# A change to a kernel

A Trainium2 kernel in raw Bass. Each change is traced through the code before it is run; then its result is given, and at the end why.

## The inputs

From the reference program:

~~~python
D_MODEL = 1024
BATCH = 1
SEQ = 512
DEPTH = 2
A_HEADS = 4
A_DK = 128
A_DV = 128
A_KD = A_HEADS * A_DK
A_WIDTH = A_HEADS * A_DV
A_CHUNK = 64
B_Q_HEADS = 8
B_KV_HEADS = 2
B_HEAD_DIM = 64
B_WIDTH = B_Q_HEADS * B_HEAD_DIM
B_KV_WIDTH = B_KV_HEADS * B_HEAD_DIM
WINDOW = 128
ROPE_DIM = B_HEAD_DIM // 4
ROPE_THETA = 500000.0
AB_IN_WIDTH = 2 * A_KD + 2 * A_WIDTH + B_WIDTH + 2 * B_KV_WIDTH
AB_OUT_WIDTH = A_WIDTH + B_WIDTH
POOL_WINDOWS = (2, 4, 8, 16)
POOL_GROUPS = 4
POOL_GROUP = D_MODEL // POOL_GROUPS
D_FF = 2816
CONV_WIDTH = 3
N_EVEN = (DEPTH + 1) // 2
N_ODD = DEPTH // 2
ALPHA = (2.0 * DEPTH) ** 0.25
BETA = (8.0 * DEPTH) ** -0.25
LN_EPS = 1e-5
RMS_EPS = 1e-6
F32 = jnp.float32
GRID_W = 64
CTX_LEN = 256
N_EVEN_2 = (DEPTH + 1) // 2
N_ODD_2 = DEPTH // 2
EPS = 1e-6
RWKV_HEAD = 64
RWKV_HEADS = (3 * D_MODEL // 4) // RWKV_HEAD
RWKV_W = RWKV_HEADS * RWKV_HEAD
LORA_W = 64
LORA_A = 64
FOUR_GROUPS = 4
FOUR_W = D_MODEL - RWKV_W
MIX_W = RWKV_W + FOUR_W
def setup_inputs(seed=0):
    out = dict(first_inputs(seed))
    for name, value in second_inputs(seed + 1).items():
        if name != "x":
            out[name + "_2"] = value
    return out
def setup_inputs(seed=0):
    import zlib
    import numpy as np
    out = dict(_drawn_inputs(seed))
    spreads = {}
    factors = {'hgrn_norm_g': 8.0,
     'attn_sinks': 8.0,
     'pool_scale': 8.0,
     'ffn_conv_b': 7.052,
     'ev_w2_2': 5.269,
     'ev_lnx_b_2': 4.407}
    for name, (base, spread) in spreads.items():
        noise = np.random.default_rng([zlib.crc32(name.encode()), seed]).standard_normal(out[name].shape)
        drawn = base * np.exp(spread * noise) if base else spread * noise
        out[name] = __import__('jax').numpy.asarray(drawn.astype(out[name].dtype))
    for name, factor in factors.items():
        out[name] = (out[name] * factor).astype(out[name].dtype)
    return out
~~~

## The kernel

This version passes the check below. Parts that the changes do not touch are left out, as marked.

~~~python
from contextlib import ExitStack
import math
import numpy as np
import concourse.bass as bass
from concourse import mybir
F32 = mybir.dt.float32
I32 = mybir.dt.int32
ALU = mybir.AluOpType
ACT = mybir.ActivationFunctionType
AX = mybir.AxisListType
P = 128
D = 1024
DT = D // P
T = 512
# ... lines 15 to 65 left out
def constants():
# ... lines 67 to 103 left out
    c0, c1, cr = (np.concatenate([np.asarray(t[n], np.float32) for n, _ in group], 1) for group in (CONSTS, FIRST_CONSTS, RW_CONSTS))
# ... lines 105 to 116 left out
    c2 = np.concatenate([np.asarray(q[n], np.float32) for n, _ in CONSTS2], 1)
# ... lines 118 to 126 left out
    c3 = np.concatenate([np.asarray(f[n], np.float32) for n, _ in DFT], 1)
    return c0, c1, cr, c2, c3
DEEP = ((0, 4), (4, 4), (8, 3))
DOWN = [(0, 0), (0, 1), (0, 2), (0, 3), (1, 0), (1, 1), (2, 0), (2, 1), (1, 2), (1, 3), (2, 2), (2, 3)]
ND = len(DOWN)
PE, DVE, ACTE, POOL = "pe_done", "dve_done", "act_done", "pool_done"
# ... lines 133 to 137 left out
class Core:
# ... lines 139 to 144 left out
        self.ps = ctx.enter_context(nc.psum_tensor("ps", [P, 8, 512], F32))
# ... lines 146 to 160 left out
    def when(self, *event):
        key, value = self.known.get(event, (PE, 1))
        assert value > 0, event
        return self.sems[key], value
# ... lines 165 to 173 left out
    def slab(self, name, i):
        return self.slabs.index((name, i))
    def slot(self, g):
        size = SLOT if g < self.second else SLOT2
        return self.ring[:, g % NSLOT * size:(g % NSLOT + 1) * size]
    def slab_view(self, name, i, kt, width):
        return self.slot(self.slab(name, i))[:, 0:kt * width].rearrange("p (k n) -> p k n", k=kt)
# ... lines 181 to 192 left out
def slab_order():
    out = [("ab_in", i) for i in range(7)] + [("ab_out", i) for i in range(4)]
    down = lambda l: [(f"w_down{l}_{h}", q) for h, q in DOWN]
    out += [("w_up0", i) for i in range(FT)] + down(0) + [("pool_w", 0)]
    out += [("w_up1", i) for i in range(FT)] + down(1)
    out += [("ev_in", i) for i in range(15)] + [("ev_out", i) for i in range(4)]
    return out + [("od_in", i) for i in range(16)] + [("od_out", i) for i in range(4)]
# ... lines 200 to 214 left out
def slabs_sp(k):
# ... lines 216 to 225 left out
    for g, (name, i) in enumerate(k.slabs):
# ... lines 227 to 229 left out
        sp.dma_start(k.slot(g)[:, 0:src.shape[1]], src).then_inc(*k.lands(f"ring_full{g % NSLOT}", "slab", g))
# ... lines 231 to 265 left out
def dense_dve(k, name, n_tiles, splits, evac, first=0, deep=None):
    v, nb = k.nc.vector, len(splits)
    deep = deep or 8 // nb
    for n in range(n_tiles):
        v.wait_ge(*k.when("mm", name, first, n))
        evac(n, [k.ps[:, (n % deep) * nb + b, 0:tn] for b, (_, tn) in enumerate(splits)])\
# ... lines 272 to 393 left out
def rows_dve(k, st, name, gate, sq, between, bank=lambda n: n % 4):
# ... lines 395 to 473 left out
        if n in (2, 4):
            less_mean_dve(k, st, order[n + 2] // 2)
            v.wait_ge(*k.now(DVE))
        normal_dve(k, st, kk)
        if extra and n == 3:
            extra(k, 0)
def shifted_norm_act(k, st):
    a = k.nc.scalar
    a.wait_ge(*k.when(st, "mean"))
    a.activation(k.ln_rs[:], k.ln_mu[:], ACT.Square).then_inc(*k.says(ACTE, st, "mean square"))
    a.wait_ge(*k.when(st, "spread"))
    rstd_act(k, k.ln_rs[:], k.ln_rs[:], 1.0, LN_EPS, st, "rstd")
def norm_kept_act(k, st, order):
    a = k.nc.scalar
    ga, ba = k.sc[:, 1, :], k.sc[:, 2, :]
    for kk in order:
        a.wait_ge(*k.when(st, "normal", kk))
        a.activation(k.XA[:, kk, :], k.R[:, kk, :], ACT.Identity, bias=ba[:, kk:kk + 1], scale=ga[:, kk:kk + 1])\
            .then_inc(*k.says(ACTE, st, "x", kk))
def norm_out_act(k, st, order):
    a = k.nc.scalar
    ga, ba, gh, bh = (k.sc[:, j, :] for j in range(1, 5))
    for kk in order:
        a.wait_ge(*k.when(st, "normal", kk))
        a.activation(k.H[:, kk, 0:T], k.R[:, kk, :], ACT.Identity, bias=bh[:, kk:kk + 1], scale=gh[:, kk:kk + 1])\
            .then_inc(*k.says(ACTE, st, "h", kk))
    for kk in order:
        a.activation(k.XA[:, kk, :], k.R[:, kk, :], ACT.Identity, bias=ba[:, kk:kk + 1], scale=ga[:, kk:kk + 1])\
            .then_inc(*k.says(ACTE, st, "x", kk))
def left_blocks(k, l, n):
    wv = k.slab_view(f"w_up{l}", n, DT, 2 * P).rearrange("p (i e) (m n) -> p i e m n", e=2, m=2)
    return {(m, e): wv[:, :, e, m, :] for m in range(2) for e in range(2)}
def right_block(k, e, s, i0=0, i1=4):
    return k.H[:, 2 * i0 + e:2 * i1:2, s * HALF:(s + 1) * HALF]
HALF = T // 2
PRODUCT_AT = {1: (0, 0), 2: (0, 1), 6: (1, 0), 5: (1, 1), 3: (2, 0), 7: (2, 1), 4: (3, 0)}
def product(k, n, j):
    bank, s = PRODUCT_AT[j]
    return k.ps[:, 4 * (n % 2) + bank, s * HALF:(s + 1) * HALF]
def left_sums_dve(k, l, n):
    v, A, S = k.nc.vector, left_blocks(k, l, n), k.LS[n % 2]
    v.wait_ge(*k.when("slab", k.slab(f"w_up{l}", n)))
    if n >= 2:
        v.wait_ge(*k.when("products", l, n - 2, 3))
    elif n == 1:
        v.wait_ge(*k.when(("norm", l, 0), "x", DT - 1))
    v.tensor_tensor(S[:, 2, :, :], A[0, 0], A[1, 0], ALU.subtract).then_inc(*k.says(DVE))
    settled(k, v.tensor_tensor(S[:, 0, :, :], A[1, 0], A[1, 1], ALU.add))
    settled(k, v.tensor_tensor(S[:, 1, :, :], S[:, 0, :, :], A[0, 0], ALU.subtract))
    v.tensor_tensor(S[:, 3, :, :], A[0, 1], S[:, 1, :, :], ALU.subtract).then_inc(*k.says(DVE, "left sums", l, n))
def right_sums_dve(k, l, h):
    v, R = k.nc.vector, k.RS4
    v.wait_ge(*k.when(("norm", l, 0), "h", 4 * h + 3))
    B = {(e, s): right_block(k, e, s, 2 * h, 2 * h + 2) for e in range(2) for s in range(2)}
    t1, t2, t3, t4 = (R[:, j, 2 * h:2 * h + 2, :] for j in range(4))
    v.tensor_tensor(t3, B[1, 1], B[0, 1], ALU.subtract).then_inc(*k.says(DVE))
# ... lines 530 to 535 stand in the diff
        return pe.matmul(product(k, n, j), lhsT[:, i, :], rhs[:, i, :], start=(i == 0), stop=(i == 3))
    for n in range(FT):
        g = k.slab(f"w_up{l}", n)
        A, S, R = left_blocks(k, l, n), k.LS[n % 2], k.RS4
        B = {(e, s): right_block(k, e, s) for e in range(2) for s in range(2)}
        first = ((1, A[0, 0], B[0, 0]), (2, A[0, 1], B[1, 0]))
        middle = ((6, S[:, 1, :, :], R[:, 1, :, :]), (5, S[:, 0, :, :], R[:, 0, :, :]))
        third = (3, S[:, 3, :, :], B[1, 1])
        late = ((7, S[:, 2, :, :], R[:, 2, :, :]), (4, A[1, 1], R[:, 3, :, :]))
        pe.wait_ge(*k.when("slab", g))
# ... lines 546 to 551 stand in the diff
                times(n, *first[0], i)
                pe.wait_ge(*k.when(st, "h", 2 * i + 1))
                times(n, *third, i)
            for i in range(4):
                mm = times(n, *first[1], i)
            mm.then_inc(*k.says(PE, "products", l, n, 0))
            for h in range(2):
                pe.wait_ge(*k.when("right sums", l, h))
                for j, terms in ((0, middle[0]), (2, late[0]), (3, late[1])):
                    for i in range(2 * h, 2 * h + 2):
                        mm = times(n, *terms, i)
                    if h and j:
                        mm.then_inc(*k.says(PE, "products", l, n, j))
            for i in range(4):
                mm = times(n, *middle[1], i)
            mm.then_inc(*k.says(PE, "products", l, n, 1))
            k.mark(PE, "slab used", g)
            continue
        for terms in first:
            for i in range(4):
                mm = times(n, *terms, i)
        mm.then_inc(*k.says(PE, "products", l, n, 0))
        pe.wait_ge(*k.when("left sums", l, n))
        for terms in middle:
            for i in range(4):
                mm = times(n, *terms, i)
        mm.then_inc(*k.says(PE, "products", l, n, 1))
        for terms in (third, late[0]):
            for i in range(4):
                mm = times(n, *terms, i)
        mm.then_inc(*k.says(PE, "products", l, n, 2))
        for i in range(4):
            mm = times(n, *late[1], i)
        mm.then_inc(*k.says(PE, "products", l, n, 3))
        k.mark(PE, "slab used", g)
def ffn_act(k, l):
    a = k.nc.scalar
    if l == 0:
        a.wait_ge(*k.when("c2 rows"))
        a.activation(k.c2_rows[:], k.c2_rows[:], ACT.Silu).then_inc(*k.says(ACTE, "c2"))
    for n in range(FT):
        C = k.C[:, n % 2, :]
        a.wait_ge(*k.when("products", l, n, 0))
        a.wait_ge(*(k.when("ffn v", l, n - 2) if n >= 2 else k.when(("norm", l, 0), "x", DT - 1)))
        a.copy(k.P1[:, n % 2, :], product(k, n, 1)).then_inc(*k.says(ACTE, "first product", l, n))
        a.wait_ge(*k.when("ffn u", l, n))
        if n >= 2:
            a.wait_ge(*k.when("ffn g", l, n - 2))
        a.activation(C, k.U[:, n % 2, 2:T + 2], ACT.Identity, bias=k.p(f"conv{l}", 4 * n + 3, 1), scale=k.p(f"conv{l}", 4 * n + 2, 1))\
            .then_inc(*k.says(ACTE, "ffn tap", l, n))
        a.wait_ge(*k.when("ffn conv", l, n))
        a.activation(C, C, ACT.Silu).then_inc(*k.says(ACTE, "ffn silu", l, n))
def ffn_dve(k, l):
    v = k.nc.vector
    v.memset(k.U[:, :, 0:2], 0.0).then_inc(*k.says(DVE, "ffn pad", l))
    for h in range(2):
        right_sums_dve(k, l, h)
    for n in range(FT):
# ... lines 610 to 621 left out
        v.tensor_tensor(U[:, HALF + 2:T + 2], X[:, 1, :], p(3), ALU.add).then_inc(*k.says(DVE, "ffn u", l, n))
# ... lines 623 to 625 left out
        v.tensor_tensor(V[:, HALF:T], X[:, 2, :], p(5), ALU.add).then_inc(*k.says(DVE, "ffn v", l, n))
        v.wait_ge(*k.when("ffn tap", l, n))
        settled(k, v.scalar_tensor_tensor(C, U[:, 1:T + 1], w(1), C, ALU.mult, ALU.add))
        v.scalar_tensor_tensor(C, U[:, 0:T], w(0), C, ALU.mult, ALU.add).then_inc(*k.says(DVE, "ffn conv", l, n))
# ... lines 630 to 633 left out
        v.wait_ge(*k.when("ffn silu", l, n))
        v.tensor_tensor(k.G[:, n, :], C, V[:], ALU.mult).then_inc(*k.says(DVE, "ffn g", l, n))
# ... lines 636 to 643 left out
def down_left(k, l, it):
    h, q = DOWN[it]
    ni = down_pairs(it)[1]
    name = f"w_down{l}_{h}"
    wv = k.slab_view(name, q, 2 * ni, 2 * P).rearrange("p (i e) (m n) -> p i e m n", e=2, m=2)
    A = {(m, e): wv[:, :, e, m, :] for m in range(2) for e in range(2)}
    room = k.slot(k.slab(name, q))[:, 16 * P:(16 + ni) * P].rearrange("p (i n) -> p i n", n=P)
    D = k.DL[it % 2]
    return A, {1: D[:, 0, 0:ni, :], 2: D[:, 1, 0:ni, :], 3: A[1, 0], 4: room}
def down_left_pool(k, l, it):
    g, (h, q) = k.nc.gpsimd, DOWN[it]
    A, S = down_left(k, l, it)
    g.wait_ge(*k.when("slab", k.slab(f"w_down{l}_{h}", q)))
    if it:
        g.wait_ge(*(k.when("down products", l, it - 2, 3) if it >= 2 else k.when("products", l, FT - 1, 3)))
# ... lines 659 to 663 left out
    g.tensor_tensor(S[4], A[0, 1], S[2], ALU.subtract).then_inc(*k.says(POOL, "down left", l, it))
def first_right_pool(k, l):
    g = k.nc.gpsimd
    B, R = down_right(k, 0)
    g.wait_ge(*k.when("ffn g", l, 7))
    g.tensor_tensor(R[1], B[0, 1], B[0, 0], ALU.subtract).then_inc(*k.says(POOL))
    g.wait_ge(*k.now(POOL))
    g.tensor_tensor(R[2], B[1, 1], R[1], ALU.subtract).then_inc(*k.says(POOL))
    g.tensor_tensor(R[3], B[1, 1], B[0, 1], ALU.subtract).then_inc(*k.says(POOL))
    g.wait_ge(*k.now(POOL))
    g.tensor_tensor(R[4], B[1, 0], R[2], ALU.subtract).then_inc(*k.says(POOL, "down right", l, 0))
def down_right_dve(k, l, h, j):
    v = k.nc.vector
    B, R = down_right(k, DOWN.index((h, 0)))
    if j == 0:
        if h == 1:
            v.wait_ge(*k.when("products", l, FT - 1, 3))
        else:
            v.wait_ge(*k.when("down products", l, 3, 3))
        v.tensor_tensor(R[1], B[0, 1], B[0, 0], ALU.subtract).then_inc(*k.says(DVE))
        v.wait_ge(*k.now(DVE))
    if j == 1:
        v.tensor_tensor(R[2], B[1, 1], R[1], ALU.subtract).then_inc(*k.says(DVE))
    if j == 2:
        v.tensor_tensor(R[3], B[1, 1], B[0, 1], ALU.subtract).then_inc(*k.says(DVE))
        v.wait_ge(*k.now(DVE))
    if j == 3:
        v.tensor_tensor(R[4], B[1, 0], R[2], ALU.subtract).then_inc(*k.says(DVE, "down right", l, h))
def ffn_down_pe(k, l):
    pe, st, ones, sq = k.nc.tensor, ("norm", l, 1), k.c("ones"), k.down_sq
    for it, (h, q) in enumerate(DOWN):
        g, ni = k.slab(f"w_down{l}_{h}", q), down_pairs(it)[1]
        A, S = down_left(k, l, it)
        B, R = down_right(k, it)
        steps = (((A[0, 0], B[0, 0], 1), (A[0, 1], B[1, 0], 2)), ((S[2], R[2], 6), (S[1], R[1], 5)), ((S[4], B[1, 1], 3), (S[3], R[3], 7)), ((A[1, 1], R[4], 4),))
        pe.wait_ge(*k.when("slab", g))
        pe.wait_ge(*k.when("ffn g", l, (7, 15, FT - 1)[h]))
        pe.wait_ge(*(k.when("down done", l, it - 2) if it >= 2 else k.when("ffn v", l, FT - 2 + it)))
        for e, terms in enumerate(steps):
            if e == 1:
                pe.wait_ge(*k.when("down left", l, it))
                pe.wait_ge(*k.when("down right", l, h))
            if e == 2 and l == 1 and it == 2:
                pe.wait_ge(*k.when("down done", l, 1))
                context_sum_pe(k)
            if e == 3 and l == 1 and it == 3:
                pe.wait_ge(*k.when("context rstd"))
            if e == 3 and it == 8:
                pe.wait_ge(*k.when(st, "half"))
                for j in range(2):
                    mm = pe.matmul(k.ps[:, DOWN_C, :], ones, sq[:, j, :], start=(j == 0), stop=(j == 1))
                mm.then_inc(*k.says(PE, st, "half sum"))
            if e == 3 and it == 9:
                pe.wait_ge(*k.when(st, "half mean"))
                if l == 0:
                    pe.wait_ge(*k.when("down done", l, 8))
                    bias_sum_pe(k)
            if e == 3 and it == 10 and l == 0:
                pe.wait_ge(*k.when("bias read"))
            if e == 3 and it == ND - 1:
# ... lines 724 to 729 stand in the diff
            for left, right, j in terms:
                for i in range(ni):
                    mm = pe.matmul(product(k, it, j), left[:, i, :], right[:, i, :], start=(i == 0), stop=(i == ni - 1))
            mm.then_inc(*k.says(PE, "down products", l, it, e))
        k.mark(PE, "slab used", g)
    for n in (6, 7):
        pe.wait_ge(*k.when("down tile", l, n))
        mm = pe.matmul(k.ps[:, DOWN_MEAN, :], ones, k.R[:, n, :], start=False, stop=(n == 7))
        if n == 7:
            mm.then_inc(*k.says(PE, st, "sum"))
        pe.wait_ge(*k.when(st, "square", n))
        mm = pe.matmul(k.ps[:, DOWN_SQUARE, :], ones, sq[:, n, :], start=False, stop=(n == 7))
        if n == 7:
            mm.then_inc(*k.says(PE, st, "variance"))
def down_act(k, l, late=None):
    a, st, sq, R = k.nc.scalar, ("norm", l, 1), k.down_sq, k.R
    for it in range(ND):
        a.wait_ge(*k.when("down products", l, it, 0))
        if it >= 2:
            a.wait_ge(*k.when("down first used", l, it - 2))
        a.copy(k.DP[:, it % 2, :], product(k, it, 1)).then_inc(*k.says(ACTE, "down first", l, it))
        if l == 1 and it == 0:
            context_squares_act(k)
        if l == 1 and it == 2:
            context_rstd_act(k)
        if l == 1 and it == 4:
            context_h_act(k)
        if it == 9:
            for j in range(2):
                a.wait_ge(*k.when(st, "shifted", j))
                a.activation(sq[:, pair(j), :], R[:, pair(j), :], ACT.Square).then_inc(*k.says(ACTE, st, "square", j))
    a.wait_ge(*k.when("down tile", l, 5))
    a.activation(sq[:, 4:6, :], R[:, 4:6, :], ACT.Square).then_inc(*k.says(ACTE, st, "square", 5))
    for n in (6, 7):
        if late and n == 7:
            late(k)
        a.wait_ge(*k.when("down tile", l, n))
        a.activation(sq[:, n, :], R[:, n, :], ACT.Square).then_inc(*k.says(ACTE, st, "square", n))
def down_evac_dve(k, l, it, middle=None):
    v, gate, (h, q) = k.nc.vector, k.MOD[l][:, 40:48, 0], DOWN[it]
    t0, t1 = 2 * q, 2 * q + 1
    g0, g1 = gate[:, t0:t0 + 1], gate[:, t1:t1 + 1]
    R, X = k.R, k.down_sq[:, 7, :].rearrange("p (a t) -> p a t", a=2)
    base = R if h else k.XA
    halves = lambda x: x.rearrange("p (a t) -> p a t", a=2)
    at = 4 * (it % 2)
    seconds = flat(k.ps[:, at:at + 3, :]).rearrange("p (a t) -> p a t", t=HALF)[:, 1:5:3, :]
    first = k.DP[:, it % 2, :]
    v.wait_ge(*k.when("down first", l, it))
    v.scalar_tensor_tensor(R[:, t0, 0:HALF], first, g0, base[:, t0, 0:HALF], ALU.mult, ALU.add).then_inc(*k.says(DVE))
    v.wait_ge(*k.when("down products", l, it, 1))
    settled(k, v.tensor_tensor(X[:, 0, :], first, product(k, it, 6), ALU.add), "down first used", l, it)
    settled(k, v.tensor_tensor(X[:, 1, :], X[:, 0, :], product(k, it, 5), ALU.add))
    settled(k, v.scalar_tensor_tensor(R[:, t0, HALF:T], X[:, 1, :], g0, base[:, t0, HALF:T], ALU.mult, ALU.add))
    if middle:
        middle()
    v.wait_ge(*k.when("down products", l, it, 2))
    v.scalar_tensor_tensor(halves(R[:, t0, :]), seconds, g0, halves(R[:, t0, :]), ALU.mult, ALU.add).then_inc(*k.says(DVE, "down tile", l, t0, h))
    if h == 2:
        k.mark(DVE, "down tile", l, t0)
    settled(k, v.scalar_tensor_tensor(halves(R[:, t1, :]), X, g1, halves(base[:, t1, :]), ALU.mult, ALU.add))
    settled(k, v.scalar_tensor_tensor(halves(R[:, t1, :]), over_two(product(k, it, 7)), g1, halves(R[:, t1, :]), ALU.mult, ALU.add))
    v.wait_ge(*k.when("down products", l, it, 3))
    v.scalar_tensor_tensor(R[:, t1, 0:HALF], product(k, it, 4), g1, R[:, t1, 0:HALF], ALU.mult, ALU.add).then_inc(*k.says(DVE, "down done", l, it))
    if h == 2:
        k.mark(DVE, "down tile", l, t1)
# ... lines 796 to 844 left out
def ab_tile_pe(k, tile, bank, depth=range(DT)):
# ... lines 846 to 1043 left out
        rows, bank = slice(64 * r, 64 * r + 64), 4 + 2 * r
# ... lines 1045 to 1050 left out
    S = k.SM[b % 2]
# ... lines 1052 to 1057 left out
        bank = 4 + 2 * r
# ... lines 1059 to 1066 left out
        rows, bank = slice(64 * r, 64 * r + 64), 4 + 2 * r
# ... lines 1068 to 1076 left out
    S = k.SM[b % 2]
# ... lines 1078 to 1096 left out
    S, st = k.SM[b % 2], k.stats[:, b % 2, :, :]
# ... lines 1098 to 1115 left out
        bank = 4 + 2 * r
# ... lines 1117 to 1123 left out
        rows, bank = slice(64 * r, 64 * r + 64), 4 + 2 * r
# ... lines 1125 to 1238 left out
    for j, bank in enumerate((0, 1, 4, 5)):
# ... lines 1240 to 1427 left out
def pool_weights_act(k):
    a, gh = k.nc.scalar, k.sc[:, 3, :]
    wv = k.slab_view("pool_w", 0, DT, 2 * P)
    a.wait_ge(*k.when("slab", k.slab("pool_w", 0)))
# ... lines 1432 to 1458 left out
    settled(k, v.tensor_tensor(src[:, :, PAD + 1:], h[:, :, 1:], h[:, :, 0:T - 1], ALU.add))
    while n < w:
        settled(k, v.tensor_tensor(dst[:, :, PAD:], src[:, :, PAD:], src[:, :, PAD - n:PAD - n + T], ALU.add))
        src, dst = dst, src
        n *= 2
    fix = k.f("pool_fix", g * 16, 16).unsqueeze(1).broadcast_to([P, 2, 16])
    settled(k, v.tensor_tensor(src[:, :, PAD:PAD + 16], src[:, :, PAD:PAD + 16], fix, ALU.mult))
    v.scalar_tensor_tensor(k.pooled[:, pair(g), :], src[:, :, PAD:], 1.0 / w, h, ALU.mult, ALU.subtract).then_inc(*k.says(DVE, "pooled", g))
def pads_pool(k):
    g = k.nc.gpsimd
    g.wait_ge(*k.when(("norm", 0, 1), "variance"))
    for x in (k.pool_a, k.pool_b):
        g.memset(x[:, :, 0:PAD], 0.0).then_inc(*k.says(POOL))
    k.mark(POOL, "pads")
    g.wait_ge(*k.now(POOL))
def pool_dve(k):
    v, st, rows = k.nc.vector, ("norm", 1, 0), ROWS["pool"]
    v.wait_ge(*k.when("pads"))
    pg = k.sc[:, 5, :]
    for n in range(DT):
        for g in ((3,), (), (2,), (), (1,), (), (), ())[n]:
            pooled_dve(k, g)
        r = rows[n]
        v.wait_ge(*k.when("mm", "pool", 0, n))
        v.wait_ge(*k.when(("norm", 0, 1), "x", r))
        v.scalar_tensor_tensor(k.R[:, r, :], k.ps[:, n % 4, :], pg[:, r:r + 1], k.XA[:, r, :], ALU.mult, ALU.add)\
            .then_inc(*k.says(DVE, "evac", "pool", 0, n))
        if n == 5:
            v.wait_ge(*k.now(DVE))
            v.tensor_tensor(k.pool_a[:, 0, 0:T], k.R[:, 4, :], k.R[:, 5, :], ALU.add).then_inc(*k.says(DVE, "pool sum"))
            v.wait_ge(*k.when(st, "square", 5))
            v.tensor_tensor(k.pool_b[:, 0, 0:T], k.pool_sq[:, 4, :], k.pool_sq[:, 5, :], ALU.add).then_inc(*k.says(DVE, "pool square sum"))
    k.mark(DVE, "pool rows")
    norm_scalars_dve(k, 1, 0)
    left_sums_dve(k, 1, 0)
    shifted_norm_dve(k, st)
def pool_act(k):
    a, st, rows = k.nc.scalar, ("norm", 1, 0), ROWS["pool"]
    for n, r in enumerate(rows):
        a.wait_ge(*k.when("evac", "pool", 0, n))
        a.activation(k.pool_sq[:, r, :], k.R[:, r, :], ACT.Square).then_inc(*k.says(ACTE, st, "square", n))
    shifted_norm_act(k, st)
def pool_sums_pe(k, n):
    pe, st, r, ones = k.nc.tensor, ("norm", 1, 0), ROWS["pool"][n], k.c("ones")
    pe.wait_ge(*k.when("evac", "pool", 0, n))
    mm = pe.matmul(k.ps[:, MEAN_BANK, :], ones, k.R[:, r, :], start=(n == 0), stop=(n == DT - 1))
    if n == DT - 1:
        mm.then_inc(*k.says(PE, st, "sum"))
    pe.wait_ge(*k.when(st, "square", n))
    mm = pe.matmul(k.ps[:, SQUARE_BANK, :], ones, k.pool_sq[:, r, :], start=(n == 0), stop=(n == DT - 1))
    if n == DT - 1:
        mm.then_inc(*k.says(PE, st, "variance"))
def pool_pe(k):
    pe, g, rows, ones = k.nc.tensor, k.slab("pool_w", 0), ROWS["pool"], k.c("ones")
    wv = k.slab_view("pool_w", 0, DT, 2 * P)
    pe.wait_ge(*k.when("slab", g))
# ... lines 1515 to 1520 stand in the diff
        for kk in range(2):
            mm = pe.matmul(k.ps[:, n % 4, :], wv[:, 2 * j + kk, a * P:(a + 1) * P], k.pooled[:, 2 * j + kk, :], start=(kk == 0), stop=(kk == 1))
        mm.then_inc(*k.says(PE, "mm", "pool", 0, n))
        if n in (3, 5):
            for m in (n - 3, n - 2):
                pool_sums_pe(k, m)
    k.mark(PE, "slab used", g)
    pe.wait_ge(*k.when("pool sum"))
    pe.matmul(k.ps[:, MEAN_BANK, :], ones, k.pool_a[:, 0, 0:T], start=False, stop=False)
    pe.wait_ge(*k.when("pool square sum"))
    pe.matmul(k.ps[:, SQUARE_BANK, :], ones, k.pool_b[:, 0, 0:T], start=False, stop=False)
    for n in (6, 7):
        pool_sums_pe(k, n)
def context_in_act(k):
    k.nc.scalar.wait_ge(*k.when("products", 1, FT - 2, 3))
    k.nc.scalar.dma_start(k.XC[:], k.dram["ctx"]).then_inc(*k.lands("ctx_in0", "ctx", 0))
def context_squares_act(k):
    a = k.nc.scalar
    a.wait_ge(*k.when("ctx", 0))
    a.wait_ge(*k.when("ffn g", 1, FT - 1))
    for j in range(2):
        hs = slice(4 * j, 4 * j + 4)
        a.activation(k.xsq[:, hs, :], k.XC[:, hs, :], ACT.Square).then_inc(*k.says(ACTE, "context square", j))
def context_squares_dve(k):
    v, x = k.nc.vector, k.xsq
    v.wait_ge(*k.when("context square", 1))
    settled(k, v.tensor_tensor(x[:, 0:4, :], x[:, 0:4, :], x[:, 4:8, :], ALU.add))
    settled(k, v.tensor_tensor(x[:, 0:2, :], x[:, 0:2, :], x[:, 2:4, :], ALU.add))
    v.tensor_tensor(x[:, 0, :], x[:, 0, :], x[:, 1, :], ALU.add).then_inc(*k.says(DVE, "context squares"))
def context_sum_pe(k):
    pe = k.nc.tensor
    pe.wait_ge(*k.when("context squares"))
    pe.matmul(k.ps[:, DOWN_C, 0:TC], k.c("ones"), k.xsq[:, 0, :], start=True, stop=True).then_inc(*k.says(PE, "context sum"))
def context_rstd_act(k):
    k.nc.scalar.wait_ge(*k.when("context sum"))
    rstd_act(k, k.xsq[:, 4, :], k.ps[:, DOWN_C, 0:TC], 1.0 / D, EPS, "context rstd")
def context_norm_dve(k):
    v = k.nc.vector
    pre_scalars_dve(k, 0, 1)
    v.wait_ge(*k.when("context rstd"))
    for j in range(2):
        hs = slice(4 * j, 4 * j + 4)
        v.tensor_tensor(k.H[:, hs, 0:TC], k.XC[:, hs, :], over_two(k.xsq[:, 4, :], 4), ALU.mult).then_inc(*k.says(DVE, "context normal", j))
def context_h_act(k):
    a = k.nc.scalar
    for kk in range(DT):
        a.wait_ge(*k.when("context normal", kk // 4))
        h = k.H[:, kk, 0:TC]
        a.activation(h, h, ACT.Identity, bias=k.MOD2[0][:, kk, 1:2], scale=k.sc[:, 7, kk:kk + 1]).then_inc(*k.says(ACTE, "context h", kk))
def pre_scalars_dve(k, layer, n):
    v, sc = k.nc.vector, k.sc[:, 6 + n, :]
    settled(k, v.tensor_scalar(sc, k.MOD2[layer][:, 8:16, n], 1.0, None, ALU.add))
    settled(k, v.tensor_tensor(sc, sc, k.p("norm_pre", layer * 8, 8), ALU.mult))
PRE_BANK = 3
def pre_norm_dve(k, layer, X):
    v, st = k.nc.vector, ("pre", layer)
# ... lines 1577 to 1579 left out
def pre_norm_act(k, layer):
    a, st = k.nc.scalar, ("pre", layer)
# ... lines 1582 to 1587 left out
def pre_sum_pe(k, layer, kk):
    pe, st = k.nc.tensor, ("pre", layer)
# ... lines 1590 to 1593 left out
def last_norm_act(k):
    a, st = k.nc.scalar, ("norm", 1, 1)
    g, b = k.p("ln_g", 24, 8), k.p("ln_b", 24, 8)
    for kk in range(DT):
        a.wait_ge(*k.when(st, "normal", kk))
        a.activation(k.sq[:, kk, :], k.R[:, kk, :], ACT.Square, bias=b[:, kk:kk + 1], scale=g[:, kk:kk + 1]).then_inc(*k.says(ACTE, "pre0 square", kk))
        k.mark(ACTE, ("pre", 0), "square", kk)
# ... lines 1601 to 1629 left out
def out_rstd_act(k, st, parts, bank=OUT_BANK):
# ... lines 1631 to 1649 left out
def early_out_pe(k):
    pe = k.nc.tensor
    pe.wait_ge(*k.when("slab", k.slab("ev_out", 0)))
    pe.wait_ge(*k.when("head done", RT - 3))
    pe.wait_ge(*k.when("fourier gated", 1))
    pe.wait_ge(*k.when("by token", RT - 1, 5))
    for b in (1, 0):
        even_out_part_pe(k, 0, b, EARLY_DEPTH, True, True, 4 + b).then_inc(*k.says(PE, "early out", b))
def early_out_act(k):
    a = k.nc.scalar
    for b in (1, 0):
        t0, tn = ALL[b]
        a.wait_ge(*k.when("early out", b))
        a.copy(k.EO[:, t0:t0 + tn], k.ps[:, 4 + b, 0:tn]).then_inc(*k.says(ACTE, "early out kept", b))
def early_out_back_pe(k, b):
    t0, tn = ALL[b]
    k.nc.tensor.wait_ge(*k.when("early out kept", b))
    k.nc.tensor.matmul(k.ps[:, b, 0:tn], k.c("ident"), k.EO[:, t0:t0 + tn], start=True, stop=False)
    even_out_part_pe(k, 0, b, (RT - 2,), False, False)
def even_out_part_pe(k, n, b, depth, start, stop, bank=None):
    g, (t0, tn) = n // 2, ALL[b]
    wv = k.slab_view("ev_out", g, DT, 2 * P)
    bank = 2 * (n % 2) + b if bank is None else bank
    for kk in depth:
        mm = k.nc.tensor.matmul(k.ps[:, bank, 0:tn], wv[:, kk, (n % 2) * P:(n % 2 + 1) * P], k.O[:, kk, t0:t0 + tn],
                                start=(start and kk == depth[0]), stop=(stop and kk == depth[-1]))
    return mm
def last_head_pe(k):
    pe, p, others = k.nc.tensor, RT - 1, (0, 1, 2, 3, 4, 6, 7)
    pe.wait_ge(*k.when("head done", RT - 2))
    for b in (1, 0):
        early_out_back_pe(k, b)
    pe.wait_ge(*k.when("out added", p))
    wide_mm(k, 4, k.r("cen64"), k.O[:, p, :], "head mean", p)
    even_out_part_pe(k, 1, 0, others, True, False)
    pe.wait_ge(*k.when("head squares", p))
    wide_mm(k, 6, k.r("blk64"), k.SQ, "head variance", p)
    even_out_part_pe(k, 1, 1, others, True, False)
def even_out_pe(k):
    pe, st, ones = k.nc.tensor, EVEN_POST, k.c("ones")
    pe.wait_ge(*k.when("head done", RT - 1))
    for n in range(DT):
        if n >= 2:
            pe.wait_ge(*k.when("slab", k.slab("ev_out", n // 2)))
            pe.wait_ge(*k.when("evac", "ev_out", 0, n - 2))
        for b in range(2):
            if n < 2:
                mm = even_out_part_pe(k, n, b, (RT - 1,), False, True)
            elif n == DT - 1 and b == 1:
                even_out_part_pe(k, n, b, range(5), True, False)
                pe.wait_ge(*k.when(st, "squares added", 5))
                pe.wait_ge(*k.when(st, "square", 6))
                for t0, tn in ALL:
                    for j in (0, 1, 6):
                        pe.matmul(k.ps[:, OUT_BANK[tn], 0:tn], ones, out_squares(k, st, tn)[:, j, :], start=(j == 0), stop=False)
                mm = even_out_part_pe(k, n, b, range(5, DT), False, True)
            else:
                mm = even_out_part_pe(k, n, b, range(DT), True, True)
        mm.then_inc(*k.says(PE, "mm", "ev_out", 0, n))
        if n % 2:
            k.mark(PE, "slab used", k.slab("ev_out", n // 2))
# ... lines 1711 to 1718 stand in the diff
    post_gates_dve(k, 0, 0, 1)
    pre_scalars_dve(k, 1, 0)
    pre_scalars_dve(k, 1, 1)
    out_rows_dve(k, EVEN_POST, "ev_out", k.H, ALL, (k.sc[:, 0, :], k.sc[:, 5, :]))
    v.wait_ge(*k.when("latents in", 0))
    rows_added_dve(k, EVEN_POST, k.H[:, :, TC:TA], k.XA)
    pre_norm_dve(k, 1, k.XA)
    late_context_dve(k)
def even_out_act(k):
    a = k.nc.scalar
    out_squares_act(k, EVEN_POST, "ev_out", ALL)
    out_rstd_act(k, EVEN_POST, ALL)
    for kk in range(DT):
        a.wait_ge(*k.when(EVEN_POST, "x", kk))
        a.activation(k.sq2[:, kk, :], k.XA[:, kk, :], ACT.Square).then_inc(*k.says(ACTE, ("pre", 1), "square", kk))
    pre_norm_act(k, 1)
    late_context_act(k)
def even_out_pool(k):
    g = k.nc.gpsimd
    g.dma_start(k.XA[:], k.latents).then_inc(*k.lands("latents_in0", "latents in", 0))
    g.dma_start(k.XC[:], k.dram["ctx"]).then_inc(*k.lands("ctx_in1", "ctx", 1))
    g.dma_start(k.C2[:], k.dram["consts2"]).then_inc(*k.lands("consts2_in", "consts2"))
    g.wait_ge(*k.when(EVEN_POST, "x", 7))
    g.dma_start(k.latents, k.XA[:]).then_inc(*k.lands("latents_out1", "latents out", 1))
def late_context_dve(k):
    v, x = k.nc.vector, k.sqc
    v.wait_ge(*k.when("ctx", 1))
    v.wait_ge(*k.when(EVEN_POST, "rstd", TC))
    rs = k.ln_mu[:, 0:TC]
    for j in range(2):
        hs = slice(4 * j, 4 * j + 4)
        c = k.H[:, hs, 0:TC]
        settled(k, v.tensor_tensor(c, c, over_two(rs, 4), ALU.mult))
        v.tensor_tensor(k.XC[:, hs, :], k.XC[:, hs, :], c, ALU.add).then_inc(*k.says(DVE, "late context", j))
    v.wait_ge(*k.when("late context square", 1))
    settled(k, v.tensor_tensor(x[:, 0:4, :], x[:, 0:4, :], x[:, 4:8, :], ALU.add))
    settled(k, v.tensor_tensor(x[:, 0:2, :], x[:, 0:2, :], x[:, 2:4, :], ALU.add))
    v.tensor_tensor(x[:, 0, :], x[:, 0, :], x[:, 1, :], ALU.add).then_inc(*k.says(DVE, "late context squares"))
def late_context_act(k):
    a = k.nc.scalar
    for j in range(2):
        hs = slice(4 * j, 4 * j + 4)
        a.wait_ge(*k.when("late context", j))
        a.activation(k.sqc[:, hs, :], k.XC[:, hs, :], ACT.Square).then_inc(*k.says(ACTE, "late context square", j))
def late_context_h_act(k):
    a = k.nc.scalar
    a.wait_ge(*k.when("late context sum"))
    rstd_act(k, k.ln_mu[:, 0:TC], k.ps[:, 7, 0:TC], 1.0 / D, EPS, "late context rstd")
    for kk in range(DT):
        a.wait_ge(*k.when("late context normal", kk // 4))
        h = k.H[:, kk, 0:TC]
        a.activation(h, h, ACT.Identity, bias=k.MOD2[1][:, kk, 1:2], scale=k.sc[:, 7, kk:kk + 1]).then_inc(*k.says(ACTE, "late context h", kk))
def late_context_sum_pe(k):
    pe = k.nc.tensor
    pe.wait_ge(*k.when("late context squares"))
    pe.matmul(k.ps[:, 7, 0:TC], k.c("ones"), k.sqc[:, 0, :], start=True, stop=True).then_inc(*k.says(PE, "late context sum"))
# ... lines 1775 to 1780 left out
def odd_out_dve(k):
    post_gates_dve(k, 1, 5, 0)
    out_rows_dve(k, ODD_POST, "od_out", k.H, [(0, T)], (k.sc[:, 5, :],), ODD_BANKS)
# ... lines 1784 to 1850 left out
def even_lead_pe(k):
# ... lines 1852 to 1861 left out
    for s in range(2):
        for kk in range(DT):
            if s == 0:
                pe.wait_ge(*k.when(("pre", 0), "h", kk))
# ... lines 1866 to 1969 left out
def lora_free_pe(k, q, what, d):
# ... lines 1971 to 1980 left out
    elif q > 1:
        pe.wait_ge(*k.when("head centred", q - 2))
# ... lines 1983 to 2029 left out
def last_tiles_pe(k):
    pe = k.nc.tensor
    pe.wait_ge(*k.when("head centred", RT - 2))
# ... lines 2033 to 2087 left out
def both_norms_act(k, q):
    a, p = k.nc.scalar, q - 2
    key_floor_act(k, q)
    a.wait_ge(*k.when("head variance", p))
    a.activation(k.SQ[:], flat_ps(k, 0, TA), ACT.Ln, bias=k.c("eps", 2, 1), scale=1.0 / 64).then_inc(*k.says(ACTE, "head variance read", p))
    a.wait_ge(*k.when("key squares", q))
    settled_act(k, a.activation(k.KS[:], k.KS[:], ACT.Ln, bias=k.c("eps", 4, 1)))
    a.activation(k.SQ[:], k.SQ[:], ACT.Exp, scale=-0.5).then_inc(*k.says(ACTE, "head rstd", p))
# ... lines 2096 to 2135 left out
        for bank, keys, side in ((2 * (n % 2), k.A, 0), (2 * (n % 2) + 1, k.F, 1)):
# ... lines 2137 to 2281 left out
def combine_pe(k, p):
# ... lines 2283 to 2285 left out
    pe.wait_ge(*(k.when("head variance read", p - 1) if p else k.when("four gate", 1)))
# ... lines 2287 to 2293 left out
    pe.wait_ge(*(k.when("key squares", p + 1) if p + 1 < RT else k.when("head gate", p)))
# ... lines 2295 to 2433 left out
def head_mean_pe(k, p):
# ... lines 2435 to 2438 left out
    wide_mm(k, 0, k.r("cen64"), k.O[:, p, :], "head mean", p)
def head_centred_act(k, p):
    a, centred = k.nc.scalar, flat_ps(k, 4 if p == RT - 1 else 0, TA)
    a.wait_ge(*k.when("head mean", p))
    a.wait_ge(*(k.when("head done", p - 1) if p else k.when("fourier gated", 1)))
    a.activation(k.SQ[:], centred, ACT.Square).then_inc(*k.says(ACTE, "head squares", p))
    a.copy(k.O[:, p, :], centred).then_inc(*k.says(ACTE, "head centred", p))
def head_gate_act(k, p):
    a, bank, to = k.nc.scalar, 2 if p == RT - 1 else 0, gate_home(k, p)
    a.wait_ge(*k.when("tile", f"g{p}"))
    if p < RT - 1:
        a.wait_ge(*(k.when("head done", p - 1) if p else k.when("fourier gated", 0)))
# ... lines 2451 to 2453 left out
    a.activation(to[:, TC:TA], k.ps[:, bank + 1, :], ACT.Silu).then_inc(*k.says(ACTE, "head gate", p))
    log_exp_act(k)
def head_variance_pe(k, p):
    pe = k.nc.tensor
    pe.wait_ge(*k.when("head squares", p))
    if p < RT - 1:
        pe.wait_ge(*k.when("head gate", p))
    wide_mm(k, 0, k.r("blk64"), k.SQ, "head variance", p)
def head_rstd_act(k, p):
    a = k.nc.scalar
    a.wait_ge(*k.when("head variance", p))
    settled_act(k, a.activation(k.SQ[:], flat_ps(k, 6 if p == RT - 1 else 0, TA), ACT.Ln, bias=k.c("eps", 2, 1), scale=1.0 / 64), "head variance read", p)
    a.activation(k.SQ[:], k.SQ[:], ACT.Exp, scale=-0.5).then_inc(*k.says(ACTE, "head rstd", p))
def head_done_dve(k, p):
    v, O = k.nc.vector, k.O[:, p, :]
    v.wait_ge(*k.when("head rstd", p))
    v.wait_ge(*k.when("head centred", p))
    settled(k, v.tensor_tensor(O, O, k.SQ[:], ALU.mult))
    settled(k, v.tensor_scalar(O, O, rw(k, p, 7), rw(k, p, 8), ALU.mult, ALU.add))
    v.wait_ge(*k.when("head gate", p))
    v.tensor_tensor(O, O, gate_home(k, p), ALU.mult).then_inc(*k.says(DVE, "head done", p))
# ... lines 2475 to 2578 left out
def rw_consts_pool(k):
    g = k.nc.gpsimd
    g.wait_ge(*k.when("down products", 1, ND - 1, 1))
# ... lines 2582 to 2619 left out
def fold_left(k, m):
    wv = k.slab_view("od_in", fold_slab(m), DT, 2 * P).rearrange("p (i e) (m n) -> p i e m n", e=2, m=2)
# ... lines 2622 to 2626 left out
def fold_left_dve(k, m):
    v, (A, S) = k.nc.vector, fold_left(k, m)
    v.wait_ge(*k.when("slab", k.slab("od_in", fold_slab(m))))
# ... lines 2630 to 2644 left out
def fold_pe(k, m):
    pe, what, (A, S) = k.nc.tensor, FOLDS[m][0], fold_left(k, m)
# ... lines 2647 to 2652 left out
    pe.wait_ge(*k.when("slab", k.slab("od_in", fold_slab(m))))
# ... lines 2654 to 2673 left out
    k.mark(PE, "slab used", k.slab("od_in", fold_slab(m)))
# ... lines 2675 to 2706 left out
def odd_queries_pe(k):
    pe = k.nc.tensor
    g = k.slab("od_in", 0)
    wv = k.slab_view("od_in", 0, DT, 2 * P)
    pe.wait_ge(*k.when("slab", g))
    for kk in range(DT):
        pe.wait_ge(*k.when(("pre", 1), "h", kk))
# ... lines 2714 to 2721 left out
def odd_queries_dve(k):
    v = k.nc.vector
    v.wait_ge(*k.when(("pre", 1), "h", DT - 1))
# ... lines 2725 to 2787 left out
def value_unit_pe(k, u):
    pe, s, t = k.nc.tensor, u // NC, u % NC
    g = k.slab("od_in", 12 + s)
    wv = k.slab_view("od_in", 12 + s, DT, 2 * P)
# ... lines 2792 to 2845 left out
        b.bank = 4 * n
# ... lines 2847 to 2870 left out
    ps = flat_ps(k, b.bank, TA).rearrange("p (c t) -> p c t", t=P)
# ... lines 2872 to 2908 left out
    for c in range(NL):
        o, a = k.ps[:, b.bank + 2, c * P:(c + 1) * P], slice(c * P, (c + 1) * P)
        pe.matmul(o, k.V[:, 2 + c, h * P:(h + 1) * P], b.ATT[:, c, :], start=True, stop=False)
        pe.matmul(o, b.R[:, 0, c, :], b.QX[:, 0, a], start=False, stop=False)
        mm = pe.matmul(o, b.R[:, 1, NL - 1 - c, :], b.QX[:, 1, a], start=False, stop=True)
    mm.then_inc(*k.says(PE, "retention out", h))
def retention_square_act(k, h):
    a, b = k.nc.scalar, k.heads[h % 2]
    a.wait_ge(*k.when("retention out", h))
    a.activation(b.QX[:, 0, :], k.ps[:, b.bank + 2, :], ACT.Square).then_inc(*k.says(ACTE, "retention square", h))
def retention_gated_dve(k, h):
    v, b = k.nc.vector, k.heads[h % 2]
    v.wait_ge(*k.when("retention square", h))
    v.tensor_tensor(b.QX[:, 1, :], k.ps[:, b.bank + 2, :], k.Gr[:, h, :], ALU.mult).then_inc(*k.says(DVE, "retention out kept", h))
def retention_sum_pe(k, h):
    pe, b = k.nc.tensor, k.heads[h % 2]
    pe.wait_ge(*k.when("retention square", h))
    pe.matmul(k.ps[:, b.bank, :], k.c("ones"), b.QX[:, 0, :], start=True, stop=True).then_inc(*k.says(PE, "retention sum", h))
def retention_rstd_act(k, h):
    a, b = k.nc.scalar, k.heads[h % 2]
    a.wait_ge(*k.when("retention sum", h))
    settled_act(k, a.activation(b.RS, k.ps[:, b.bank, :], ACT.Ln, bias=k.c("eps", 1, 1), scale=1.0 / P), "retention sum read", h)
    a.activation(b.RS, b.RS, ACT.Exp, scale=-0.5).then_inc(*k.says(ACTE, "retention rstd", h))
def retention_done_dve(k, h):
    v, b = k.nc.vector, k.heads[h % 2]
    v.wait_ge(*k.when("retention rstd", h))
    v.wait_ge(*k.when("retention out kept", h))
    v.tensor_tensor(k.Q[:, h, :], b.QX[:, 1, :], b.RS, ALU.mult).then_inc(*k.says(DVE, "retained", h))
def odd_product_pe(k, n, kk):
    wv = k.slab_view("od_out", n // 2, DT, 2 * P)
    return k.nc.tensor.matmul(k.ps[:, ODD_BANKS[n % 4], :], wv[:, kk, (n % 2) * P:(n % 2 + 1) * P], k.Q[:, kk, :], start=(kk == 0), stop=(kk == DT - 1))
ODD_BANKS, ODD_SUM = (3, 7, 0, 1), 5
EARLY_PRODUCTS = {(6, 0): [(0, kk) for kk in range(4)], (6, 1): [(1, kk) for kk in range(4)], (6, 2): [(0, 4), (1, 4)], (7, 0): [(0, 5), (1, 5)]}
def fill_pe(k, h, i):
    pe = k.nc.tensor
    if NC + 3 * h + i < 4 * NC:
        value_unit_pe(k, NC + 3 * h + i)
        return
    for n, kk in EARLY_PRODUCTS.get((h, i), ()):
        pe.wait_ge(*k.when("slab", k.slab("od_out", 0)))
        pe.wait_ge(*k.when("value kept", 4 * NC - 1))
        pe.wait_ge(*k.when("retained", kk))
        odd_product_pe(k, n, kk)
def fill_act(k, h, i):
    if NC + 3 * h + i < 4 * NC:
        value_unit_act(k, NC + 3 * h + i)
def retention_pe(k):
    for u in range(NC):
        value_unit_pe(k, u)
    for h in range(RH):
        retention_scores_pe(k, h)
        if h:
            retention_out_pe(k, h - 1)
        fill_pe(k, h, 0)
        if h:
            retention_sum_pe(k, h - 1)
# ... lines 2965 to 2970 stand in the diff
        retention_scores_dve(k, h)
        if h:
            retention_gated_dve(k, h - 1)
            retention_done_dve(k, h - 1)
        retention_walk_dve(k, h)
    retention_gated_dve(k, RH - 1)
    retention_done_dve(k, RH - 1)
def retention_act(k):
    log_exp_act(k)
    for u in range(NC):
        value_unit_act(k, u)
    for h in range(RH):
        if h:
            retention_square_act(k, h - 1)
        fill_act(k, h, 0)
        if h:
            retention_rstd_act(k, h - 1)
        fill_act(k, h, 1)
        fill_act(k, h, 2)
    retention_square_act(k, RH - 1)
    retention_rstd_act(k, RH - 1)
def odd_out_pe(k):
    pe, ones, st = k.nc.tensor, k.c("ones"), ODD_POST
    def done(n, mm):
        mm.then_inc(*k.says(PE, "mm", "od_out", 0, n))
        if n % 2:
            k.mark(PE, "slab used", k.slab("od_out", n // 2))
    pe.wait_ge(*k.when("retained", 6))
    for n in range(2):
        odd_product_pe(k, n, 6)
    retention_sum_pe(k, RH - 1)
    pe.wait_ge(*k.when("slab", k.slab("od_out", 1)))
    for kk in range(7):
        odd_product_pe(k, 2, kk)
    pe.wait_ge(*k.when("retained", 7))
    for n in range(3):
        done(n, odd_product_pe(k, n, 7))
    for n in range(3, DT):
        if n % 2 == 0:
            pe.wait_ge(*k.when("slab", k.slab("od_out", n // 2)))
        if n >= 4:
            pe.wait_ge(*k.when("evac", "od_out", 0, n - 4))
        for kk in range(DT):
            if n == DT - 1 and kk == 5:
                pe.wait_ge(*k.when(st, "squares added", 5))
                pe.wait_ge(*k.when(st, "square", 6))
                for j in (0, 1, 6):
                    pe.matmul(k.ps[:, ODD_SUM, :], ones, k.sq[:, j, :], start=(j == 0), stop=False)
            mm = odd_product_pe(k, n, kk)
        done(n, mm)
    pe.wait_ge(*k.when(st, "square", DT - 1))
    pe.matmul(k.ps[:, ODD_SUM, :], ones, k.sq[:, DT - 1, :], start=False, stop=True).then_inc(*k.says(PE, st, "sum", T))
BASE, LIMIT = 4128, 57342
def lay_memory(k):
    k.par = k.at("params_sb", [P, P_N])
    k.cst = k.at("consts_sb", [P, C_N])
# ... lines 3027 to 3056 left out
    k.S = k.at("S", [P, NCH - 1, AH, P])
# ... lines 3058 to 3133 left out
def tensor_program(k):
# ... lines 3135 to 3145 left out
    end("pre 0")
# ... lines 3147 to 3154 left out
def vector_program(k):
# ... lines 3156 to 3171 left out
    end("pre 0")
    after(k, v, "pre 0")
# ... lines 3174 to 3182 left out
def scalar_program(k):
# ... lines 3184 to 3206 left out
    end("pre 0")
    after(k, a, "pre 0")
# ... lines 3209 to 3216 left out
    out_squares_act(k, ODD_POST, "od_out", [(0, T)], ODD_BANKS)
    out_rstd_act(k, ODD_POST, [(0, T)], {T: ODD_SUM})
def gpsimd_program(k):
# ... lines 3220 to 3231 left out
    end("pre 0")
    after(k, g, "pre 0")
# ... lines 3234 to 3259 left out
def lay_out(a):
# ... lines 3261 to 3273 left out
    for l in range(DEPTH):
        uv = np.concatenate([np.concatenate([n * P + r(P), FF + n * P + r(P)]) for n in range(FT)])
        out[f"w_up{l}"] = slabs(a["ffn_w_up"][l], uv)
        for h, (i0, ni) in enumerate(DEEP):
            out[f"w_down{l}_{h}"] = slabs(np.asarray(a["ffn_w_down"][l])[2 * i0 * P:2 * (i0 + ni) * P], None)
# ... lines 3279 to 3283 left out
    out["pool_w"] = np.ascontiguousarray(np.asarray(a["pool_w"][0]).reshape(4, 2, P, 256).transpose(2, 0, 1, 3)).reshape(1, P, -1)
# ... lines 3285 to 3292 left out
    out["od_in"] = slabs(a["od_w_in_2"][0], np.concatenate([r(2048), 3072 + r(1024), 2048 + r(1024)]))
    out["od_out"] = slabs(a["od_w_out_2"][0], None)
# ... lines 3295 to 3311 left out
    out["params"] = np.concatenate([p[n] for n, _ in PARAMS], 1)
    out["consts"], out["first_consts"], out["rw_consts"], out["consts2"], out["dft"] = constants()
    return out
def kernel(**inputs):
# ... lines 3316 to 3319 left out
    for _ in range(2):
# ... lines 3321 to 3330 left out
~~~

## The check

Each version is built for the chip and then run in the instruction-level simulator with its race detector on. The run must end, and the outputs must be finite and agree with the reference within bounds. A version can fail by a data race, a semaphore race, a deadlock, NaN or inf, wrong values, a read of memory that it has not written, or a refusal by the build. The simulator fills memory that was never written with NaN and refuses most reads of bytes that still belong to an earlier tile.

## Change 1, to the kernel above

~~~diff
--- before.py
+++ after.py
@@ -530,6 +530,13 @@
     settled(k, v.tensor_tensor(t1, B[0, 1], B[0, 0], ALU.subtract))
     settled(k, v.tensor_tensor(t2, B[1, 1], t1, ALU.subtract))
     v.tensor_tensor(t4, B[1, 0], t2, ALU.subtract).then_inc(*k.says(DVE, "right sums", l, h))
+IDLE_BANK = {"ffn": 6, "pool": 6, "pre": 6, "down": 6, "head": 6}
+def idle_products_pe(k, name, i, bank, n):
+    g = k.slab(name, i)
+    k.nc.tensor.wait_ge(*k.when("slab", g))
+    w = k.slot(g)
+    for _ in range(n):
+        k.nc.tensor.matmul(k.ps[:, bank, :], w[:, 0:P], w[:, 0:T], start=True, stop=True)
 def ffn_pe(k, l):
     pe, st = k.nc.tensor, ("norm", l, 0)
     def times(n, j, lhsT, rhs, i):
@@ -546,6 +553,7 @@
         if n >= 2:
             pe.wait_ge(*k.when("ffn v", l, n - 2))
         if n == 0:
+            idle_products_pe(k, f"w_up{l}", 0, IDLE_BANK["ffn"], 5)
             pe.wait_ge(*k.when("left sums", l, n))
             for i in range(4):
                 pe.wait_ge(*k.when(st, "h", 2 * i))
@@ -724,6 +732,7 @@
                 pe.wait_ge(*k.when("down done", l, it - 1))
                 pe.wait_ge(*k.when(st, "upper"))
                 pe.matmul(k.ps[:, DOWN_MEAN, :], ones, k.ln_mu[:], start=True, stop=False)
+                idle_products_pe(k, f"w_down{l}_{h}", q, IDLE_BANK["down"], 2)
                 pe.wait_ge(*k.when(st, "squares added"))
                 for j in range(2):
                     pe.matmul(k.ps[:, DOWN_SQUARE, :], ones, sq[:, j, :], start=(j == 0), stop=False)
@@ -1515,6 +1524,8 @@
     pe.wait_ge(*k.when("pool weights"))
     for n, r in enumerate(rows):
         j, a = r // 2, r % 2
+        if n in (0, 2):
+            idle_products_pe(k, "pool_w", 0, IDLE_BANK["pool"], 9 if n == 0 else 6)
         pe.wait_ge(*k.when("pooled", j))
         if n >= 4:
             pe.wait_ge(*k.when("evac", "pool", 0, n - 4))
@@ -1711,8 +1722,10 @@
     pe.wait_ge(*k.when(st, "square", DT - 1))
     for t0, tn in reversed(ALL):
         pe.matmul(k.ps[:, OUT_BANK[tn], 0:tn], ones, out_squares(k, st, tn)[:, DT - 1, :], start=False, stop=True).then_inc(*k.says(PE, st, "sum", tn))
+    idle_products_pe(k, "od_in", 0, IDLE_BANK["pre"], 4)
     for kk in range(DT):
         pre_sum_pe(k, 1, kk)
+    idle_products_pe(k, "od_in", 0, IDLE_BANK["pre"], 2)
 def even_out_dve(k):
     v = k.nc.vector
     post_gates_dve(k, 0, 5, 0)
@@ -2965,6 +2978,7 @@
         fill_pe(k, h, 1)
         retention_states_pe(k, h)
         fill_pe(k, h, 2)
+    idle_products_pe(k, "od_out", 0, IDLE_BANK["head"], 2)
     retention_out_pe(k, RH - 1)
 def retention_dve(k):
     for h in range(RH):
~~~

### Trace

1. The diff, in order.
 - Hunk 1 adds `IDLE_BANK` (every entry 6) and `idle_products_pe`. It waits for the slab's load, then issues `n` matmuls into `k.ps[:, bank, :]`, stationary `w[:, 0:P]`, moving `w[:, 0:T]`, each `start=True, stop=True`. It increments nothing.
 - Hunk 2: `ffn_pe`, n = 0, five products before the wait on "left sums".
 - Hunk 3: `ffn_down_pe`, `e == 3 and it == ND - 1`, two products on slab (`w_down{l}_{h}`, q), after the `DOWN_MEAN` matmul.
 - Hunk 4: `pool_pe`, nine products at n = 0 and six at n = 2, on `pool_w`.
 - Hunk 5: `even_out_pe`, four and two products on `od_in` 0, around the `pre_sum_pe` calls.
 - Hunk 6: `retention_pe`, two products on `od_out` 0, before `retention_out_pe(k, RH - 1)`.

2. Are the operands legal? The output is 128 partitions by 512 fp32, which is 2048 bytes. The Trainium skill's PSUM page gives one bank as 2 KiB, 512 fp32, so it fits exactly. The stationary operand has 128 columns and the moving one 512. The slab for `it = 11` has `ni` pairs, at most 4, viewed as `2 * ni` by 256 columns. DEEP's last entry is (8, 3), so 6 * 256 = 1536 columns, and columns 0 to 511 have landed. Nothing unwritten is read at this call.

3. Can the slab bytes change under the read in hunk 3? `down_left_pool` writes S[4] into `room`, which starts at column 16 * 128 = 2048. The product reads columns 0 to 511, and the "slab used" mark comes after the step loop. The two ranges are disjoint, so this read holds.

4. Hunk 2, bank 6 at n = 0. `product` gives bank `4 * (n % 2) + bank`: n = 0 writes banks 0 to 3, n = 1 banks 4 to 7. The idle writes precede the n = 1 products on the same engine, and the same skill page says matmuls start and complete in program order. Each n = 1 group opens with `start=True`, so leftovers are overwritten. Who read bank 6 before, at the end of the preceding norm? The values of `MEAN_BANK` and `SQUARE_BANK` and the l = 0 lead-in are not printed; nothing printed shows a fault here.

5. Hunk 3, the bank numbers by hand. ND = 12, so the block runs at `it = 11`, where `it % 2` is 1 and the products sit in banks 4 to 7. From `PRODUCT_AT`: 1 and 2 in bank 4, 6 and 5 in bank 5, 6-bank entries `3: (2, 0)` and `7: (2, 1)` in bank 4 + 2 = 6, and 4 in bank 7. `DOWN[11]` is (2, 3).

 The steps of that trip are: e = 0 products 1, 2; e = 1 products 6, 5; e = 2 products 3, 7; e = 3 product 4. Step e = 2 therefore fills bank 6, first half product 3, second half product 7, and increments ("down products", l, 11, 2). The next thing on the queue is the e = 3 block with the new call. Its two matmuls cover all 512 columns of bank 6 with `start=True`.

6. Who reads products 3 and 7, and when? `down_evac_dve` for it = 11 has `at = 4`. `seconds` takes flat halves 1 and 4 of banks 4 to 6: half 1 is bank 4's second half, half 4 is bank 6's first half, product 3. It is read after `v.wait_ge(*k.when("down products", l, it, 2))`. Then `over_two(product(k, it, 7))` reads bank 6's second half. Both reads come after e = 2 is complete, which is exactly when the tensor engine may move on to the idle products.

7. Does a wait between e = 2 and the new call order those reads first? Three candidates stand there.
 - `pe.wait_ge(*k.when("down done", l, it - 1))` is "down done" of 10. The vector engine raises it at the end of evacuation 10, before evacuation 11 starts. It covers banks 0 to 3.
 - `pe.wait_ge(*k.when(st, "upper"))`: the line that raises it is left out. Could it come after the reads? Evacuation 11 later waits on ("down products", l, 11, 3), which the tensor engine raises only after passing "upper". Were the vector engine to raise it after evacuation 11, both would wait for ever in the passing code. Inside the evacuation the only hook for unseen code is `middle()`, which stands before the wait on products 2 and so before both reads. From there on the printed lines raise only "down tile" 6 and unnamed increments up to the wait on products 3. An engine other than the vector one could raise it after "down tile" 6, but that would still leave the product 7 read, two instructions later, uncovered by any named event.
 - the wait inside the helper is on the slab's load, long past.

 The event that covers the bank 6 reads, "down done" of 11, is not awaited here.

8. Consequence: the tensor engine writes bank 6 while the vector engine's reads of products 3 and 7 are unordered against it. The skill's PSUM page says two engines on the same bank and quadrant at once is a collision. If the write comes first, both output tiles t0 = 6 and t1 = 7 take weight products in place of products 3 and 7, so wrong values follow too. It happens for l = 0 already.

9. Hunk 4: pool tiles use banks `n % 4`, 0 to 3, and bank 6 is not among them. The pool's sum banks are unprinted. `pool_weights_act` prepares the slab, and `pe.wait_ge(*k.when("pool weights"))` precedes the first idle product. Bank 6's previous readers, in evacuation 11, are ordered before it by the wait on "down tile" 7 at the end of `ffn_down_pe`.

10. Hunk 5: `even_out_part_pe` uses banks `2 * (n % 2) + b`, 0 to 3, with early parts in 4 and 5; `PRE_BANK` is 3, `OUT_BANK` unprinted. Could the load of `od_in` 0 fail to arrive? Its slot is freed by an earlier slab, whose "slab used" marks lie before this point on the same queue; the ring size is not printed, so this is left as not shown faulty.

11. Hunk 6: for head 7 with `b.bank` 4, `retention_out_pe` writes `b.bank + 2` = 6, with `start=True`, after the idle products on one queue. Head 5's output in bank 6 is read by `retention_gated_dve(5)`, which the vector engine runs during h = 6, before head 7's scores. Whether the states of head 7 use bank 6 is not printed. `od_out` 0 is already awaited by `EARLY_PRODUCTS`.

12. Weighing: the fault of steps 5 to 8 rests on printed lines and appears on every schedule as an unordered pair, tensor write against vector read of bank 6 at it = 11. Wrong values depend on which comes first, so the race is what the detector should report first. No hang arises, as the added waits concern slabs that load anyway. The forecast is a data race.

Verdict before the run: it fails with a data race (chance of passing: 4 in 100).

### Result

The version failed with a data race.

~~~text
PsumBankConflict: PSUM bank conflict (core 0): DVE READ(ps) and the earlier PE WRITE(ps) both use PSUM bank 6, partitions 0-31, and nothing orders them: the earlier instruction is PE instruction #1574 and engine DVE is only synchronized with PE instructions through #1571.
Prior Instruction I-2285 :  PE Matmult out=[dt.float32@ps_set+3072:[[4096, 128], [1, 512]]] in=[dt.float32@ring_58_set:[[5632, 128], [1, 512]], dt.float32@ring_58_set:[[5632, 128], [1, 128]]] start_tensor_calc=True stop_tensor_calc=True tile_size=(128, 128) tile_position=(0, 0) 
Current Instruction I-12563 : DVE TensorScalarPtr wait:S[pe_done]>=219 out=[dt.float32@R_60_set+3072:[[4096, 128], [1, 512]]] in=[dt.float32@ps_set+2304:[[4096, 128], [768, 2], [1, 256]], dt.float32@mod0_53_set+46:[[48, 128], [1, 1]], dt.float32@R_60_set+3072:[[4096, 128], [1, 512]]] op0=AluOpType.mult reverse0=False op1=AluOpType.add reverse1=False apply_transpose=False is_tensor_scalar_addr=False is_scalar_tensor_tensor=True is_tensor_tensor_scan=False negate_second_output=False  update:S[dve_done]++1
~~~

## Trying a fix

Steps 5 to 8 found this: PE #1574 is the idle matmul into bank 6, and the DVE read of ps+2304 takes product 3, with PE synchronized only through #1571. The repair needs a bank unread at it = 11 before product 4: bank 7.

~~~diff
--- before.py
+++ after.py
@@ -531,5 +531,5 @@
     settled(k, v.tensor_tensor(t2, B[1, 1], t1, ALU.subtract))
     v.tensor_tensor(t4, B[1, 0], t2, ALU.subtract).then_inc(*k.says(DVE, "right sums", l, h))
-IDLE_BANK = {"ffn": 6, "pool": 6, "pre": 6, "down": 6, "head": 6}
+IDLE_BANK = {"ffn": 6, "pool": 6, "pre": 6, "down": 7, "head": 6}
 def idle_products_pe(k, name, i, bank, n):
     g = k.slab(name, i)
~~~

Bank 7 was last read for product 4 of it = 9, and "down done" of 9 is awaited before it = 11. Product 4 of it = 11 follows on the same queue with start=True and overwrites its half; nothing printed reads the other half. DOWN_MEAN's group stays open across product 4, so it cannot be there. The remaining risk is bank 6 in the later calls, where OUT_BANK and the retention states are unprinted. Chance of passing: 84 in 100.

The patched version failed with a data race.

~~~text
PsumBankConflict: PSUM bank conflict (core 0): Activation READ(ps) and the earlier PE WRITE(ps) both use PSUM bank 6, partitions 0-31, and nothing orders them: the earlier instruction is PE instruction #7795 and engine Activation is only synchronized with PE instructions through #7791. Two engines may not access one 2048-byte PSUM bank within the same 32-partition quadrant at the same time, reads included and whether or not their bytes overlap (here partitions 0-127 on PE and 0-127 on Activation): the bank is one single-ported RAM per partition and the hardware does not arbitrate. On trn2 the NEFF runs to completion and NRT reports TRAINIUM_NC_ERROR_TYPE_PSUM_COLLISION (NRT_EXEC_COMPLETED_WITH_ERR, code 1004), a colliding read can return corrupted data and a colliding Activation or DVE write is mostly dropped; measured for every pairing of a PE write, an Activation read or write and a DVE read or write in one block, clean across quadrants and across banks. Order the two with a semaphore wait, or put them on different banks. (neuron-cc's scheduler fences such pairs, in a pass concours
~~~

### A second try, on top of the first

The first fault is gone: the "down" call raises nothing now, and another call on bank 6 shows. The message, cut at its end, has an Activation read of bank 6 after PE #7795, with Activation synchronized through #7791. The gap of four fits the four products of even_out_pe before pre_sum_pe. #7791 is then the last sum matmul into OUT_BANK, which out_rstd_act likely reads from bank 6. The line at fault is "pre": 6. Bank 4 last held the head mean, read before "head done" of RT - 1, awaited earlier. The same slip likely stands in retention_pe: head 7 owns banks 4 to 6 and its states may still be read. Bank 0, last read at "retention sum read" of head 6, is free once that is awaited.

~~~diff
--- before.py
+++ after.py
@@ -531,5 +531,5 @@
     settled(k, v.tensor_tensor(t2, B[1, 1], t1, ALU.subtract))
     v.tensor_tensor(t4, B[1, 0], t2, ALU.subtract).then_inc(*k.says(DVE, "right sums", l, h))
-IDLE_BANK = {"ffn": 6, "pool": 6, "pre": 6, "down": 7, "head": 6}
+IDLE_BANK = {"ffn": 6, "pool": 6, "pre": 4, "down": 7, "head": 0}
 def idle_products_pe(k, name, i, bank, n):
     g = k.slab(name, i)
@@ -2979,4 +2979,5 @@
         retention_states_pe(k, h)
         fill_pe(k, h, 2)
+    k.nc.tensor.wait_ge(*k.when("retention sum read", RH - 2))
     idle_products_pe(k, "od_out", 0, IDLE_BANK["head"], 2)
     retention_out_pe(k, RH - 1)
~~~

Bank 4 has no unordered printed reader during the pre-norm, and later tensor writes there follow in queue order. The added wait cannot hang: the sum of head 6 is issued earlier on the same queue and Activation reads it without needing head 7's output. Product 2 of od_out later restarts bank 0. The main risk is the unprinted entry of OUT_BANK, which could be bank 4, though the pair 6 and 7 is likelier. Chance of passing: 83 in 100.

The patched version passed the check.

The run confirms that bank 7 for the down call and the patch for the later calls pass together; the patched version was not run on a chip. It cures both reported conflicts. In the first message it is the vector engine that is synchronized with the tensor engine's instructions only through #1571, not the tensor engine itself. `OUT_BANK` and the head states in left-out lines were guessed at. The head change and its wait were not tested alone: they may add more order than needed, giving up some of the filler's early issue before `retention_out_pe(k, RH - 1)`.

## Why change 1 failed

A TensorE write and a VectorE or ScalarE read of one bank and quadrant must be ordered; the rule comes from the messages and the Trainium skill's PSUM page. Before the change, the only printed write after step `e == 2` of the last trip that names a product bank of that trip was product 4's, in bank 7, so no wait for evacuation 11 was needed.

The second fault falls under the same rule. After the last post-norm sums the tensor engine went on to `pre_sum_pe`, and nothing printed there wrote bank 6. The filler between them did so with no wait for the Activation read. That the write is this filler's rests on the gap of four, and that the read is the one in `out_rstd_act` is likely too: the bank table is left out, and the second message is cut before it names the two instructions.

A chip could raise `PSUM_COLLISION`, or lose products 3 and 7 before they are read.

The trace in hindsight. The forecast was right. Steps 5 to 7 decided it: the bank count for `it = 11`, the `seconds` read of half 4, and the absence of a wait on evacuation 11. Step 3 reaches a true end by an incomplete reason: `down_left` makes S[3] `A[1, 0]`, whose first pair lies in columns 128 to 255, inside the columns 0 to 511 that the product reads. Any write of S[3] in the left-out lines of `down_left_pool` is ordered by the wait on "down left" at `e == 1`, not by disjoint ranges. The first message settles step 7's doubt over the left-out line that raises "upper": nothing orders the write against the read. The wrong values in step 8 are not shown.

Step 10 left `OUT_BANK` as unprinted and named no fault; the second message, whose gap of four fits hunk 5's first call, likely shows one there. The patched version keeps bank 6 for "ffn" and "pool", so those places passed in the simulator. It moved "head" as well, so whether bank 6 was faulty in step 11 stays unsettled.

To carry over. When filler matmuls are added to a pipelined program, work out at each call, and in a loop for the exact trip, which PSUM bank they overwrite and whether every other engine's last access to that bank, read or write, is ordered before the filler's write; here a wait for the previous trip's evacuation does not cover the reads of this trip's own products.
